# A change to a kernel

A Trainium2 kernel in raw Bass. Each change is traced through the code before it is run; then its result is given, and at the end why.

## The inputs

From the reference program:

~~~python
D_MODEL = 1024
BATCH = 1
SEQ = 128
DEPTH = 4
DEC_BATCH = 1
DEC_SEQ = 128
PAST_LEN = 128
GRID_W = 64
N_MIXERS = 4
N_LAYERS_FOURIER = (DEPTH + 3) // 4
N_LAYERS_NA = (DEPTH + 2) // 4
N_LAYERS_GMLP = (DEPTH + 1) // 4
N_LAYERS_SSD = DEPTH // 4
N_MOD = 6
EPS = 1e-6
NEG_INF = -1e30
FNET_GROUPS = 8
FNET_GROUP_DIM = D_MODEL // FNET_GROUPS
NA_HEADS = 16
NA_HEAD_DIM = D_MODEL // NA_HEADS
NA_WIN_ROWS_MAX = 8
NA_WIN_COLS = 16
NA_COL_BLOCK = 16
NA_COL_BAND = NA_COL_BLOCK + NA_WIN_COLS
CTX_Q_BLOCK = 128
GMLP_CHUNK = 128
GMLP_DFF = 2 * D_MODEL
GMLP_GROUPS = 8
GMLP_GROUP_DIM = GMLP_DFF // GMLP_GROUPS
SSD_D_INNER = 2 * D_MODEL
SSD_HEAD_DIM = 64
SSD_HEADS = SSD_D_INNER // SSD_HEAD_DIM
SSD_GROUPS = 8
SSD_STATE = 128
SSD_CONV = 4
SSD_CHUNK = 128
SSD_CONV_DIM = SSD_D_INNER + 2 * SSD_GROUPS * SSD_STATE
SSD_PROJ = SSD_D_INNER + SSD_CONV_DIM + 2 * SSD_HEADS
MOE_GROUPS = 4
MOE_EXPERTS_PER_GROUP = 4
MOE_EXPERTS = MOE_GROUPS * MOE_EXPERTS_PER_GROUP
~~~

The reference program's inputs, by name, type and shape:

~~~text
x_prompt: float32 [1, 128, 1024]
x_sample: float32 [1, 128, 1024]
cache_k: float32 [1, 1, 16, 128, 64]
cache_v: float32 [1, 1, 16, 128, 64]
state_ssm_fwd: float32 [1, 1, 32, 64, 128]
state_ssm_bwd: float32 [1, 1, 32, 64, 128]
c: float32 [1, 1024]
c_ctx: float32 [1024]
ada_w: float32 [4, 1024, 6144]
ada_b: float32 [4, 6144]
norm1_g: float32 [4, 1024]
norm2_g: float32 [4, 1024]
final_g: float32 [1024]
fnet_w_o: float32 [1, 1024, 1024]
na_w_qkv: float32 [1, 1024, 3072]
na_w_o: float32 [1, 1024, 1024]
na_rpb: float32 [1, 16, 15, 31]
gmlp_w_in: float32 [1, 1024, 4096]
gmlp_g_v: float32 [1, 2048]
gmlp_w_s: float32 [1, 8, 128, 128]
gmlp_b_s: float32 [1, 8, 128]
gmlp_w_out: float32 [1, 2048, 1024]
ssd_w_in: float32 [1, 1024, 6208]
ssd_conv_w: float32 [1, 4, 4096]
ssd_conv_b: float32 [1, 4096]
ssd_a_log: float32 [1, 2, 32]
ssd_dt_bias: float32 [1, 2, 32]
ssd_d_skip: float32 [1, 32]
ssd_g_norm: float32 [1, 2048]
ssd_w_out: float32 [1, 2048, 1024]
moe_w_gr: float32 [4, 1024, 4]
moe_b_gr: float32 [4, 4]
moe_w_er: float32 [4, 1024, 16]
moe_b_er: float32 [4, 16]
moe_w_gate: float32 [4, 16, 1024, 512]
moe_w_up: float32 [4, 16, 1024, 512]
moe_w_down: float32 [4, 16, 512, 1024]
~~~

## The kernel

This version passes the check below. Parts that the changes do not touch are left out, as marked.

~~~python
import numpy as np
import concourse.bass as bass
from concourse import mybir
from contextlib import ExitStack
FP32 = mybir.dt.float32
ALU = mybir.AluOpType
ACT = mybir.ActivationFunctionType
AX = mybir.AxisListType
P = 128
D = 1024
DC = D // P
S = 2
T = S * P
# ... lines 14 to 16 left out
SLOT_COLS = 512
NMOD = 6
HEADS = 16
HD = 64
E = 16
EG = 4
FF = 512
# ... lines 24 to 35 left out
ROUNDS = 3
ROUND_COLS = NMOD * D // ROUNDS
# ... lines 38 to 56 stand in the diff
    MOE += [f"G{_x}.0", f"G{_x}.1", f"U{_x}.0", f"U{_x}.1"]
# ... lines 58 to 61 left out
AT = {nw: k for k, nw in enumerate(LOADS)}
# ... lines 63 to 69 left out
VEC_COLS = _n
MATS = ["ident", "ones", "t_le", "t_ge", "t_gt", "t_lt", "dft_c", "dft_s", "seq_c", "seq_ns", "na_mask", "iota"]
MAT_AT = {m: i for i, m in enumerate(MATS)}
def build(nc, a, o):
    ctx = ExitStack()
    with ctx:
# ... lines 76 to 80 left out
        hid = sb("hid", [P, S, D])
        xn = sb("xn", [P, S, D])
        at = sb("at", [P, DC, T])
        gate = sb("gate", [P, 2, S, D])
        acc = sb("acc", [P, S, D])
        mats = sb("mats", [P, len(MATS), P])
        vecs = sb("vecs", [P, VEC_COLS])
# ... lines 88 to 95 left out
        first = sb("first", [P, EG])
        stat = sb("stat", [P, 32])
        outtmp = sb("outtmp", [P, 2, SLOT_COLS])
# ... lines 99 to 165 left out
        psum = ctx.enter_context(nc.psum_tensor("psum", [P, 8, 512], FP32))
        ps = [psum[:, i, :] for i in range(8)]
# ... lines 168 to 188 left out
        vecs_in, mats_in, consts_in = sem("vecs_in"), sem("mats_in"), sem("consts_in")
        small_in = {i: sem(f"small_in{i}") for i in (1, 2, 3)}
        cond_ready = sem("cond_ready")
        x_in = sem("x_in")
# ... lines 193 to 195 left out
        turn_mm, mod_ready = sem("turn_mm"), sem("mod_ready")
        finalg_in = sem("finalg_in")
        gsc_ready = sem("gsc_ready")
        gate_mm, gate_ev = sem("gate_mm"), sem("gate_ev")
        sq_done, var_ready, rstd_ready, xn_ready = sem("sq_done"), sem("var_ready"), sem("rstd_ready"), sem("xn_ready")
        tr_mm, at_act, at_dve = sem("tr_mm"), sem("at_act"), sem("at_dve")
        o_mm, h_ready = sem("o_mm"), sem("h_ready")
# ... lines 203 to 210 left out
        y_ev, out_mm = sem("y_ev"), sem("out_mm")
        out_scaled, out_added = sem("out_scaled"), sem("out_added")
        v_go, v_w, v_gu, v_sg, v_act = sem("v_go"), sem("v_w"), sem("v_gu"), sem("v_sg"), sem("v_act")
        v_t, v_t_ev, v_y, v_scaled, v_added = sem("v_t"), sem("v_t_ev"), sem("v_y"), sem("v_scaled"), sem("v_added")
        dve_chain, pool_chain = sem("dve_chain"), sem("pool_chain")
        f1_mm, f1_ev, f2_mm, ft_ready = sem("f1_mm"), sem("f1_ev"), sem("f2_mm"), sem("ft_ready")
# ... lines 217 to 235 left out
        yt_dve = sem("yT_dve_ready")
# ... lines 237 to 242 stand in the diff
            return w[rows0:rows0 + D, cols].rearrange("(c p) n -> p c n", p=P)
# ... lines 244 to 246 left out
        def _(sp):
            def load(k, dst, src):
                if k >= RING:
                    sp.wait_ge(slot_done, k - RING + 1)
                sp.dma_start(dst, src).then_inc(full[k % RING], 16)
            def dense_of(n, w):
                kind, j = w[0], int(w[1:]) if w != "DT" else 0
                if kind == "O":
# ... lines 255 to 258 left out
                    w_out = a["gmlp_w_out"] if n == 2 else a["ssd_w_out"]
# ... lines 260 to 267 stand in the diff
                    else:
                        load(k, slot(k), dense_of(n, w))
                elif w[0] == "A":
# ... lines 271 to 278 left out
                if w == f"D{SPILL_AT - 1}.1":
                    sp.wait_ge(ov_known, n + 1)
                    flag = sp.value_load(ovi[0:1, 0:1], min_val=0, max_val=1)
                    with sp.If(flag > 0):
                        sp.wait_ge(v_go, 1 * n + 1)
                        with sp.Fori(0, E) as e:
                            for q, wn in enumerate(("moe_w_gate", "moe_w_up", "moe_w_down")):
                                if q == 0:
                                    sp.wait_ge(v_y, e * 2 + (33 * n + 1))
                                else:
                                    sp.wait_ge(v_gu, e * 2 + (33 * n + 1 + q))
                                rows = a[wn][l].rearrange("e (c p) n -> e p c n", p=P)[bass.ds(e, 1)]
                                for h in range(2):
                                    c = 4 if q < 2 else 2
                                    dst = spill_w[h].rearrange("p (c n) -> p c n", c=c)
                                    src = rows[:, :, c * h:c * h + c, :].rearrange("o p c n -> p (o c) n")
                                    sp.dma_start(dst, src).then_inc(v_w, 16)
                    with sp.Else():
                        sp.sem_inc(v_w, 96 * E)
# ... lines 298 to 313 stand in the diff
                        pool.wait_ge(h_ready, 8 * n)
# ... lines 315 to 355 left out
            pool.wait_ge(h_ready, 8 * (DEPTH - 1) + 4)
# ... lines 357 to 367 left out
        def _(pe):
            def arrive(k):
                pe.wait_ge(full[k % RING], 16 * (k // RING + 1))
            def dense_chan(k, m, dst, src=at, nk=DC):
                for c in range(nk):
                    last = nc.tensor.matmul(dst, slot(k)[:, c, m * P:(m + 1) * P], src[:, c, :],
                                            start=(c == 0), stop=(c == nk - 1))
                return last
            def dense_tok(k, s, dst, src=at, c0=0, nk=DC, start=True, stop=True, cols=SLOT_COLS, wc0=0):
                for c in range(nk):
                    last = nc.tensor.matmul(dst, src[:, c0 + c, s * P:(s + 1) * P], slot(k)[:, wc0 + c, 0:cols],
# ... lines 379 to 394 stand in the diff
                arrive(k)
                if q == 0 and 3 * l + r:
                    pe.wait_ge(ada_ev, 3 * l + r)
                for c in range(2):
                    for g in range(4):
                        last = nc.tensor.matmul(ps[7][32 * g:32 * g + 32, :], condp[:, 2 * q + c, :],
                                                slot_rows(k)[:, c, g * SLOT_COLS:(g + 1) * SLOT_COLS],
                                                start=(q == 0 and c == 0), stop=False)
                last.then_inc(slot_done, 1)
                if q == QUARTERS - 1:
                    for m in range(4):
                        for g in range(4):
                            hh, i = divmod(l * NMOD * DC + r * 16 + g * 4 + m, 96)
                            last = nc.tensor.matmul(ps[7][32 * g:32 * g + 32, m * P:(m + 1) * P],
                                                    mats[0:96, MAT_AT["ident"], i:i + 1].to_broadcast([96, 32]),
                                                    biasT[0:96, hh, :], start=False, stop=(m == 3))
                    last.then_inc(ada_mm, 1)
            def ada_turned(l, r):
                pe.wait_ge(ada_ev, 3 * l + r + 1)
                if 3 * l + r:
                    pe.wait_ge(mod_ready, 3 * l + r)
                r0, r1 = ((0, P), (64, P), (0, 64))[r]
                g0, g1 = r0 // 32, r1 // 32
                chosen = mats[r0:r1, MAT_AT["ident"], :].rearrange("p (g i) -> p g i", g=4)[:, g0:g1, 0:S]
                turned = bank(6, NMOD * DC, S)[:, r * 16:(r + 1) * 16, :].rearrange("p (g m) s -> p g m s", g=4)
                for m in range(4):
                    last = nc.tensor.matmul(turned[:, g0:g1, m, :], adarow[r0:r1, m * P:(m + 1) * P], chosen, start=True, stop=True)
                last.then_inc(turn_mm, 1)
            def gate_rows(n, which):
                pe.wait_ge(ada_ev, 3 * n + which + 2)
                for s in range(S):
                    for h in range(2):
                        g = 2 * which + h
# ... lines 428 to 439 stand in the diff
                    pe.wait_ge(xn_ready, S * t + s + 1)
                    for h in range(2):
                        for c in range(4):
# ... lines 443 to 448 stand in the diff
                at0 = VEC_AT["ada_b"][0] + 96 * hh
                last = nc.tensor.transpose(bank(5, 2, P)[0:96, hh, :], vecs[:, at0:at0 + 96], mat("ident"))
# ... lines 451 to 453 left out
            for n, l in enumerate(LAYERS):
                if n == 0:
# ... lines 456 to 461 stand in the diff
                if l == 0:
                    def fourier_rows(u):
# ... lines 464 to 466 left out
                        for gi in range(2):
                            last = nc.tensor.matmul(bank(u % 2, 2, 256)[:, gi, :], at[:, 2 * gp + gi, s * P:(s + 1) * P],
                                                    mats[:, MAT_AT["dft_c"]:MAT_AT["dft_c"] + 2, :].rearrange("p a b -> p (a b)"),
                                                    start=True, stop=True)
                        last.then_inc(f1_mm, 1)
                    def fourier_cols(u):
# ... lines 473 to 475 left out
                        for gi in range(2):
                            dst = bank(2 + u % 2, 2, P)[:, gi, :]
                            src = f1[:, u % 2, :].rearrange("p (g x c) -> p g x c", g=2, x=2)
                            nc.tensor.matmul(dst, src[:, gi, 0, :], mat("seq_c"), start=True, stop=False)
                            last = nc.tensor.matmul(dst, src[:, gi, 1, :], mat("seq_ns"), start=False, stop=True)
                        last.then_inc(f2_mm, 1)
                    for u in range(9):
                        if u < 8:
# ... lines 484 to 504 stand in the diff
                        if j < 4:
                            for mh in range(2):
                                u = 2 * j + mh
                                if u >= 4:
                                    pe.wait_ge(qk_ev, u - 3)
                                for m in range(2):
                                    last = dense_chan(k, 2 * mh + m, bank(u % 4, 2, T)[:, m, :])
                                last.then_inc(slot_done if mh else qk_mm, 1)
                        else:
                            for s in range(S):
                                b = 2 * (j - 4) + s
# ... lines 516 to 531 stand in the diff
                        last.then_inc(kt_mm, 1)
# ... lines 533 to 555 left out
                        last.then_inc(t_mm, 1)
# ... lines 557 to 564 stand in the diff
                        for hh in range(2):
                            cols = slice((2 * j + hh) * HD, (2 * j + hh + 1) * HD)
                            dst = ps[6 + u % 2][HD * hh:HD * (hh + 1), 0:P]
                            last = nc.tensor.matmul(dst, vtok[:, s, cols], pT[:, hh * (1 + s), :], start=True, stop=(s == 0))
                            if s:
                                last = nc.tensor.matmul(dst, vctx[:, 0, cols], pT[:, 2 * hh + 1, :], start=False, stop=True)
# ... lines 571 to 578 left out
                            weighted_values(i - 3)
# ... lines 580 to 586 stand in the diff
                        for x in range(2):
# ... lines 588 to 592 left out
                                    last = dense_chan(k, 2 * x + m, bank(u % 4, 2, T)[:, m, :])
# ... lines 594 to 608 stand in the diff
                        if g >= 4:
                            pe.wait_ge(sp_ev, g - 3)
                        for ci in range(2):
                            for s in range(S):
                                c = 2 * g + ci
                                last = nc.tensor.matmul(bank(g % 4, 2, T)[:, ci, s * P:(s + 1) * P],
# ... lines 615 to 621 stand in the diff
                        k = AT[n, f"X{j}"]
                        arrive(k)
                        for x in range(2):
                            u = 2 * j + x
                            if u >= 4:
                                pe.wait_ge(x_cv, u - 3)
# ... lines 628 to 636 stand in the diff
                    for s in range(S):
                        last = dense_tok(k, s, ps[4][:, s * 64:(s + 1) * 64], cols=64)
                    last.then_inc(slot_done, 1)
                    k_z = AT[n, "Z0"]
                    def z_half(j, s, half, dst):
                        last = dense_tok(k_z + j, s, dst, c0=half * DC // 2, wc0=half * DC // 2, nk=DC // 2,
# ... lines 643 to 652 left out
                    for s, d, m in cums:
                        last = nc.tensor.matmul(ps[5][:, s * 64 + d * SH:s * 64 + (d + 1) * SH], mat(m),
# ... lines 655 to 660 stand in the diff
                    def group_inputs(u):
# ... lines 662 to 728 left out
# ... lines 729 to 736 stand in the diff
                pe.wait_ge(at_dve, S * (2 * n + 2))
                pe.wait_ge(gate_ev, 8 * (n + 1))
# ... lines 739 to 745 left out
                for s in range(S):
                    for h in range(2):
# ... lines 748 to 759 stand in the diff
                    for t in range(4):
                        if t >= 2:
                            pe.wait_ge(xg_ev, 4 * G + t - 1)
                        elif g == 1:
                            pe.wait_ge(xg_ev, 4 * G + t - 1)
                        elif g:
# ... lines 766 to 814 left out
                def scatter(g):
                    G = EG * n + g
                    pe.wait_ge(y_ev, PAIRS * n + 2 * g + 2)
                    pe.wait_ge(gt_ev, G + 1)
                    for i in range(4):
                        s, j = divmod(i, 2)
                        b = 4 + (i if g == EG - 1 else i % 2)
                        if g == EG - 1:
                            if i < 2:
                                pe.wait_ge(out_scaled, 4 * (G - 1) + i + 3)
                        elif i < 2:
# ... lines 826 to 833 left out
                def spilled():
# ... lines 835 to 863 left out
# ... lines 864 to 876 stand in the diff
# ... lines 877 to 882 left out
                    elif x:
# ... lines 884 to 896 left out
        def _(act):
            A = nc.scalar.activation
            act.wait_ge(vecs_in, 16)
# ... lines 900 to 903 left out
            def ada_evicted(l, r):
                act.wait_ge(ada_mm, 3 * l + r + 1)
                if 3 * l + r:
                    act.wait_ge(turn_mm, 3 * l + r)
                if r == 0:
                    A(adarow[:, :], ps[7][:, :], ACT.Copy).then_inc(ada_ev, 1)
                elif r == 1:
                    if l:
                        act.wait_ge(gate_mm, 8 * (l - 1) + 4)
                    A(gaterow[0:64, :], ps[7][0:64, :], ACT.Copy)
                    A(adarow[64:P, :], ps[7][64:P, :], ACT.Copy).then_inc(ada_ev, 1)
                else:
                    if l:
                        act.wait_ge(gate_mm, 8 * l)
                    A(adarow[0:64, :], ps[7][0:64, :], ACT.Copy)
                    A(gaterow[64:P, :], ps[7][64:P, :], ACT.Copy).then_inc(ada_ev, 1)
            def gates(n, which):
                for s in range(S):
# ... lines 922 to 928 stand in the diff
                for s in range(S):
                    if t:
                        act.wait_ge(h_ready, 8 * n + ((3, 4)[s] if which else (-2, 0)[s]))
                    A(acc[:, s, :], hid[:, s, :], ACT.Square, accum_out=stat[:, s:s + 1]).then_inc(sq_done, 1)
                    act.wait_ge(var_ready, S * t + s + 1)
                    A(stat[:, 4 + s:5 + s], stat[:, 2 + s:3 + s], ACT.Sqrt).then_inc(rstd_ready, 1)
            def norm_scaled(n, which):
                t = 2 * n + which
                act.wait_ge(gsc_ready, 2 * n + which + 1)
                for s in range(S):
                    act.wait_ge(tr_mm, 4 * t + 2 * s + 1)
                    for c in range(4):
                        last = A(at[:, c, s * P:(s + 1) * P], bank(2 * s, 4, P)[:, c, :], ACT.Identity,
                                 scale=gscs[n % 2][:, which, c, s:s + 1], bias=modts[n % 2][:, 3 * which * DC + c, s:s + 1])
# ... lines 943 to 948 stand in the diff
                        act.wait_ge(f1_mm, u + 1)
# ... lines 950 to 952 left out
                    ada_evicted(0, 1)
                    gates(0, 0)
                elif l == 1:
                    for u in range(8):
                        j, mh = divmod(u, 2)
                        if mh:
                            act.wait_ge(slot_done, AT[n, f"Q{j}"] + 1)
                        else:
                            act.wait_ge(qk_mm, j + 1)
                        if u < 4:
# ... lines 963 to 974 stand in the diff
# ... lines 975 to 982 left out
                        if i >= 2:
# ... lines 984 to 987 left out
# ... lines 988 to 994 stand in the diff
                            act.wait_ge(slot_done, AT[n, f"I{j}"] + 1)
                        else:
                            act.wait_ge(m_mm, j + 1)
                        if j < 4:
# ... lines 999 to 1010 stand in the diff
# ... lines 1011 to 1015 left out
                else:
                    cw, cb = vec("conv_w"), vec("conv_b")
                    for u in range(17):
                        if u < 16:
                            j, x = divmod(u, 2)
                            if x:
                                act.wait_ge(slot_done, AT[n, f"X{j}"] + 1)
                            else:
                                act.wait_ge(x_mm, j + 1)
                            for m in range(2):
                                c = 2 * u + m
# ... lines 1027 to 1034 stand in the diff
                    act.wait_ge(small_in[3], 48)
# ... lines 1036 to 1040 left out
                    def gate_z(j, s, src):
                        if s:
                            act.wait_ge(slot_done, AT[n, f"Z{j}"] + 1)
                        else:
                            act.wait_ge(z_mm, j + 1)
                        A(zs[:, s, j * 512:(j + 1) * 512], src, ACT.Silu).then_inc(z_ev, 1)
# ... lines 1047 to 1098 left out
                        act.wait_ge(st_out[e], 32 * SG // 2)
# ... lines 1100 to 1108 stand in the diff
                    A(rt[:, 2 + 5 * r, :, :], rt[:, 1 + 5 * r, :, :], ACT.Exp).then_inc(rexp, 1)
# ... lines 1110 to 1128 left out
                def spilled():
                    with act.Fori(0, E) as e:
                        for s in range(S):
                            act.wait_ge(v_gu, e * 2 + (33 * n + 2))
                            act.wait_ge(v_act, e * 2 + (33 * n + s + 1))
# ... lines 1134 to 1143 stand in the diff
                    A(sgl[:, 0, :], ps[0][:, :], ACT.Silu).then_inc(sg_ready, 1)
# ... lines 1145 to 1161 left out
        def _(dve):
            V = nc.vector
            count = [0]
            def link(ins):
                count[0] += 1
                ins.then_inc(dve_chain, 1)
                dve.wait_ge(dve_chain, count[0])
            dve.wait_ge(vecs_in, 16)
            dve.wait_ge(mats_in, 16)
            dve.wait_ge(x_in, 32)
            dve.wait_ge(pool_chain, EG)
# ... lines 1173 to 1178 left out
            def norm_scale(t, s):
# ... lines 1180 to 1184 left out
                else:
                    V.tensor_scalar(xn[:, s, :], hid[:, s, :], stat[:, 4 + s:5 + s], None, ALU.mult).then_inc(xn_ready, 1)
# ... lines 1187 to 1196 left out
            def modulation(l, r):
                modt = modts[l % 2]
                dve.wait_ge(turn_mm, 3 * l + r + 1)
                if r == 0 and l >= 2:
                    dve.wait_ge(at_act, S * 2 * (l - 1))
                cols = (slice(0, 16), slice(24, 32), slice(32, 40))[r]
                V.tensor_copy(modt[:, cols, :], bank(6, NMOD * DC, S)[:, cols, :]).then_inc(mod_ready, 1)
                if r != 1:
                    w = r // 2
                    dve.wait_ge(mod_ready, 3 * l + r + 1)
                    g = vec("g1" if w == 0 else "g2")[:, l * DC:(l + 1) * DC]
                    V.scalar_tensor_tensor(gscs[l % 2][:, w, :, :], modt[:, (3 * w + 1) * DC:(3 * w + 2) * DC, :], 1.0,
                                           g.unsqueeze(2).to_broadcast([P, DC, S]), ALU.add, ALU.mult).then_inc(gsc_ready, 1)
            def add_mixer(n, k_last):
                t = 2 * n + 1
                for j in range(2):
                    for s in range(S):
# ... lines 1214 to 1216 left out
                            dve.wait_ge(o_mm, 2 * n + j + 1)
# ... lines 1218 to 1224 stand in the diff
                            dve.wait_ge(h_ready, 8 * n + 3 + s)
                            norm_scale(t, s)
            def first_of_max(vals, m, tmp, onehot, signal=None):
                link(V.tensor_tensor(tmp, vals, m.to_broadcast([P, S, EG]), ALU.is_equal))
                link(V.tensor_tensor(tmp, tmp, first[:, :].unsqueeze(1).to_broadcast([P, S, EG]), ALU.mult))
                link(V.tensor_reduce(m, tmp, AX.X, ALU.max))
# ... lines 1231 to 1287 left out
            for n, l in enumerate(LAYERS):
                if n == 0:
# ... lines 1290 to 1292 left out
                    modulation(0, 0)
                modulate(n, 0)
                if l == 0:
# ... lines 1296 to 1299 left out
                    modulation(0, 1)
                    add_mixer(n, [AT[n, "O0"], AT[n, "O1"]])
                    modulation(0, 2)
# ... lines 1303 to 1309 stand in the diff
                                dve.wait_ge(slot_done, AT[n, f"Q{4 + j}"] + 1)
# ... lines 1311 to 1317 stand in the diff
                    U = S * DC
                    for i in range(U + 4):
                        if i < U:
# ... lines 1321 to 1325 left out
                            V.tensor_reduce(nmax[:, i, :], sc, AX.X, ALU.max, negate=True).then_inc(nm_ready, 1)
# ... lines 1327 to 1337 left out
                            V.tensor_copy(oT[:, j, s * P:(s + 1) * P], ps[6 + v % 2][:, 0:P]).then_inc(ot_ready, 1)
# ... lines 1339 to 1346 stand in the diff
                    for s in range(S):
# ... lines 1348 to 1361 left out
                    add_mixer(n, [AT[n, "O1"], AT[n, "O3"]])
# ... lines 1363 to 1368 stand in the diff
                                c = 2 * u + m
                                x = xbcT[:, c, :].rearrange("p (s t) -> p s t", s=S)
                                src = bank(u % 4, 2, T)[:, m, :].rearrange("p (s t) -> p s t", s=S)
                                last = V.scalar_tensor_tensor(x[:, :, o0:o0 + w], src[:, :, i0:i0 + w], cw[:, tap * 32 + c:tap * 32 + c + 1],
# ... lines 1373 to 1376 left out
                    dve.wait_ge(slot_done, AT[n, "DT"] + 1)
# ... lines 1378 to 1432 left out
                    def group_gated(u):
# ... lines 1434 to 1439 left out
                        if s == 1:
                            for d in range(2):
                                cols = slice(d * 256, (d + 1) * 256)
# ... lines 1443 to 1475 left out
                    add_mixer(n, [AT[n, "O1"], AT[n, "O3"]])
                modulate(n, 1)
# ... lines 1478 to 1486 stand in the diff
                    if PAIRS * n + x:
                        dve.wait_ge(actT_mm, PAIRS * n + x)
                    turned = lambda v: v.rearrange("p (q c) -> p q c", c=FF // P)
                    V.tensor_tensor(actv[:, 0, :].rearrange("p (c q) -> p q c", c=FF // P), turned(sgl[:, 0, :]), turned(ps[1]), ALU.mult)\
                        .then_inc(act_ready, 1)
                def add_rows(g, i):
                    G = EG * n + g
                    s, j = divmod(i, 2)
                    cols = slice(j * 512, (j + 1) * 512)
                    b = 4 + (i if g == EG - 1 else i % 2)
                    dve.wait_ge(out_mm, 4 * G + i + 1)
                    V.tensor_tensor(outtmp[:, j, :], ps[b][:, :], gate[:, 1, s, cols], ALU.mult).then_inc(out_scaled, 1)
                    dve.wait_ge(out_scaled, 4 * G + i + 1)
                    if g:
                        dve.wait_ge(out_added, 4 * (G - 1) - n * 4 + i + 1)
                    last = V.tensor_tensor(hid[:, s, cols], hid[:, s, cols], outtmp[:, j, :], ALU.add)
                    last.then_inc(h_ready if g == EG - 1 else out_added, 1)
# ... lines 1504 to 1546 left out
                dve.wait_ge(h_ready, 8 * n + 6)
# ... lines 1548 to 1550 left out
                dve.wait_ge(h_ready, 8 * (n + 1))
# ... lines 1552 to 1602 left out
~~~

## The check

Each version is built for the chip and then run in the instruction-level simulator with its race detector on. The run must end, and the outputs must be finite and agree with the reference within bounds. A version can fail by a data race, a semaphore race, a deadlock, NaN or inf, wrong values, a read of memory that it has not written, or a refusal by the build. The simulator fills memory that was never written with NaN and refuses most reads of bytes that still belong to an earlier tile.

## Change 1, to the kernel above

~~~diff
--- before.py
+++ after.py
@@ -38,19 +38,21 @@
 QUARTERS = 4
 def ada_names(l, rounds=range(ROUNDS)):
     return [f"A{l}.{r}.{q}" for r in rounds for q in range(QUARTERS)]
-def spread(mains, extra, after):
-    out, left = [], list(extra)
-    for m, count in zip(mains, after):
-        out += [m] + left[:count]
-        left = left[count:]
-    assert not left
+EARLY = 3
+def late_ada(n):
+    rest = ada_names(n, (1, 2))
+    return rest[:EARLY], {0: rest[EARLY:4], 1: rest[4:6], 2: rest[6:8]}
+def mixed(n, mains):
+    head, after = late_ada(n)
+    out = list(head)
+    for j, m in enumerate(mains):
+        out += [m] + after.get(j, [])
     return out
-ADA_AFTER = {1: (2, 2, 2, 2, 2, 2), 2: (2, 1, 2, 1, 2, 1, 2, 1)}
 MIX = [
-    ada_names(0, (0, 1)) + ["O0", "O1"] + ada_names(0, (2,)) + ada_names(1),
-    spread([f"Q{j}" for j in range(6)], ada_names(2), ADA_AFTER[1]) + ["O0", "O1"],
-    spread([f"I{j}" for j in range(8)], ada_names(3), ADA_AFTER[2]) + [f"O{j}" for j in range(4)],
-    [f"X{j}" for j in range(8)] + ["DT"] + [f"Z{j}" for j in range(4)] + [f"O{j}" for j in range(4)],
+    ada_names(0, (0, 1)) + ["O0", "A0.2.0", "A0.2.1", "O1", "A0.2.2", "A0.2.3"] + ada_names(1, (0,)),
+    mixed(1, [f"Q{j}" for j in range(6)]) + ["O0", "O1"] + ada_names(2, (0,)),
+    mixed(2, [f"I{j}" for j in range(8)]) + [f"O{j}" for j in range(4)] + ada_names(3, (0,)),
+    mixed(3, [f"X{j}" for j in range(8)]) + ["DT"] + [f"Z{j}" for j in range(4)] + [f"O{j}" for j in range(4)],
 ]
 MOE = []
 for _x in range(PAIRS):
@@ -237,6 +239,8 @@
         ysq, yvar, yrstd, yn_ready, yt_mm, yt_ev = (sem("y_sq"), sem("y_var"), sem("y_rstd"), sem("yn_ready"),
                                                      sem("yT_mm"), sem("yT_ready"))
         kv_out, fin_ready, fin_out = sem("kv_out"), sem("fin_ready"), sem("fin_out")
+        def out_bank(j, s):
+            return (4 if j == 0 else 2) + s
         def gate_bank(s, h):
             return 4 + 2 * s + h
         def block_of(w, rows0, cols):
@@ -260,8 +264,14 @@
                     return block_of(w_out[0], j % 2 * D, slice(j // 2 * SLOT_COLS, (j // 2 + 1) * SLOT_COLS))
                 src, j = {"Q": (a["na_w_qkv"], j), "I": (a["gmlp_w_in"], j), "X": (a["ssd_w_in"], 4 + j), "Z": (a["ssd_w_in"], j)}[kind]
                 return block_of(src[0], 0, slice(j * SLOT_COLS, (j + 1) * SLOT_COLS))
+            sp.dma_start(vecs[:, :], a["vecs"]).then_inc(vecs_in, 16)
             for k, (n, w) in enumerate(LOADS):
                 l = LAYERS[n]
+                if k == 1:
+                    sp.dma_start(mats[:, :, :], a["mats"]).then_inc(mats_in, 16)
+                if k == 2:
+                    sp.dma_start(hid[:, 0, :], a["x_prompt"][0]).then_inc(x_in, 16)
+                    sp.dma_start(hid[:, 1, :], a["x_sample"][0]).then_inc(x_in, 16)
                 if "." not in w:
                     if w == "DT":
                         load(k, slot(k)[:, :, 0:64], block_of(a["ssd_w_in"][0], 0, slice(2 * D + XBC, 2 * D + XBC + 64)))
@@ -298,16 +308,13 @@
         @block.gpsimd
         def _(pool):
             pool.memset(condp[:, :, :], 0.0).then_inc(condp_zero, 1)
-            pool.dma_start(vecs[:, :], a["vecs"]).then_inc(vecs_in, 16)
-            pool.dma_start(mats[:, :, :], a["mats"]).then_inc(mats_in, 16)
-            pool.dma_start(hid[:, 0, :], a["x_prompt"][0]).then_inc(x_in, 16)
-            pool.dma_start(hid[:, 1, :], a["x_sample"][0]).then_inc(x_in, 16)
+            for j in range(EG):
+                pool.memset(first[:, j:j + 1], float(EG - j)).then_inc(pool_chain, 1)
+            pool.wait_ge(f1_mm, 1)
             pool.dma_start(wr[:, :, :, 0:EG], a["wgr"]).then_inc(consts_in, 16)
             pool.dma_start(wr[:, :, :, EG:NR], a["wer"]).then_inc(consts_in, 16)
             pool.dma_start(rbias[:, :, 0:EG], a["moe_b_gr"].partition_broadcast(P)).then_inc(consts_in, 16)
             pool.dma_start(rbias[:, :, EG:NR], a["moe_b_er"].partition_broadcast(P)).then_inc(consts_in, 16)
-            for j in range(EG):
-                pool.memset(first[:, j:j + 1], float(EG - j)).then_inc(pool_chain, 1)
             for n, l in enumerate(LAYERS):
                 if l in small_in:
                     if n:
@@ -379,16 +386,19 @@
                                             start=(start and c == 0), stop=(stop and c == nk - 1))
                 return last
             def out_proj(n, src, halves):
-                pe.wait_ge(gate_ev, 8 * n + 4)
+                pe.wait_ge(gate_ev, 8 * n + (8 if n in (1, 2) else 4))
                 for j in range(2):
                     for kk in range(halves):
                         k = AT[n, f"O{j * halves + kk}"]
                         arrive(k)
                         for s in range(S):
-                            last = dense_tok(k, s, ps[4 + 2 * j + s][:, :], src, kk * DC, DC, kk == 0, kk == halves - 1)
+                            last = dense_tok(k, s, ps[out_bank(j, s)][:, :], src, kk * DC, DC, kk == 0, kk == halves - 1)
                             if kk == halves - 1 and s == 0:
                                 last.then_inc(o_mm, 1)
                         last.then_inc(slot_done, 1)
+                    if n == 0:
+                        for q in (2 * j, 2 * j + 1):
+                            ada_slot(0, f"A0.2.{q}")
             def ada_slot(n, w):
                 l, r, q = (int(x) for x in w[1:].split("."))
                 k = AT[n, w]
@@ -428,12 +438,22 @@
                         rows = slice(64 * which, 64 * which + 64)
                         nc.tensor.matmul(ps[gate_bank(s, h)][:, :], mats[rows, MAT_AT["ident"], 32 * g + s:32 * g + s + 1].to_broadcast([64, P]),
                                          gaterow[rows, :], start=True, stop=True).then_inc(gate_mm, 1)
-            def both_gates(n):
-                pe.wait_ge(h_ready, 8 * n)
-                gate_rows(n, 0)
-                pe.wait_ge(gate_ev, 8 * n + 4)
-                gate_rows(n, 1)
-                pe.wait_ge(gate_ev, 8 * n + 8)
+            def ada_after(n, j):
+                if j == 1:
+                    ada_turned(n, 1)
+                    pe.wait_ge(h_ready, 8 * n)
+                    pe.wait_ge(mod_ready, 3 * n + 2)
+                    gate_rows(n, 0)
+                if j == 3:
+                    ada_turned(n, 2)
+                    if n < 3:
+                        pe.wait_ge(gate_ev, 8 * n + 4)
+                        pe.wait_ge(mod_ready, 3 * n + 3)
+                        gate_rows(n, 1)
+                if j == 1:
+                    pe.wait_ge(gate_ev, 8 * n + 4)
+                for w in late_ada(n)[1].get(j, []):
+                    ada_slot(n, w)
             def norm_transposes(n, which):
                 t = 2 * n + which
                 for s in range(S):
@@ -443,6 +463,9 @@
                             last = nc.tensor.transpose(bank(2 * s + h, 4, P)[:, c, :],
                                                        xn[:, s, (4 * h + c) * P:(4 * h + c + 1) * P], mat("ident"))
                         last.then_inc(tr_mm, 1)
+                    if n and which == 0:
+                        for w in late_ada(n)[0][s + 1:s + 2]:
+                            ada_slot(n, w)
             pe.wait_ge(vecs_in, 16)
             pe.wait_ge(mats_in, 16)
             for hh in range(2):
@@ -456,6 +479,8 @@
                     for q in range(QUARTERS):
                         ada_slot(0, f"A0.0.{q}")
                     ada_turned(0, 0)
+                else:
+                    ada_slot(n, late_ada(n)[0][0])
                 norm_transposes(n, 0)
                 pe.wait_ge(at_act, S * (2 * n + 1))
                 pe.wait_ge(at_dve, S * (2 * n + 1))
@@ -484,21 +509,14 @@
                             fourier_rows(u)
                         if u >= 1:
                             fourier_cols(u - 1)
-                    for q in range(QUARTERS):
-                        ada_slot(0, f"A0.1.{q}")
+                        if u % 2 and u < 8:
+                            ada_slot(0, f"A0.1.{u // 2}")
                     ada_turned(0, 1)
                     pe.wait_ge(mod_ready, 2)
                     gate_rows(0, 0)
                     pe.wait_ge(ft_ready, 8)
                     out_proj(n, ft, 1)
-                    pe.wait_ge(h_ready, 4)
-                    for q in range(QUARTERS):
-                        ada_slot(0, f"A0.2.{q}")
-                    ada_turned(0, 2)
-                    pe.wait_ge(mod_ready, 3)
-                    gate_rows(0, 1)
                 elif l == 1:
-                    done, turned = 0, 0
                     for j in range(6):
                         k = AT[n, f"Q{j}"]
                         arrive(k)
@@ -516,16 +534,8 @@
                                 pe.wait_ge(qk_ev, 5 + b)
                                 last = dense_tok(k, s, ps[b][:, :])
                                 last.then_inc(slot_done if s else v_mm, 1)
-                        if j == 0:
-                            both_gates(n)
-                        if done // QUARTERS > turned:
-                            ada_turned(n + 1, turned)
-                            turned += 1
-                        for w in ada_names(n + 1)[done:done + ADA_AFTER[n][j]]:
-                            ada_slot(n, w)
-                        done += ADA_AFTER[n][j]
-                    ada_turned(n + 1, 2)
-                    pe.wait_ge(gate_ev, 8 * n + 4)
+                        ada_after(n, j)
+                    pe.wait_ge(gate_ev, 8 * n + 8)
                     for h in range(2):
                         for c in range(4):
                             last = nc.tensor.transpose(bank(4 + h, 4, P)[:, c, :], kT[:, 4 * h + c, 0:P], mat("ident"))
@@ -557,8 +567,6 @@
                     def weighted_values(u):
                         s, j = divmod(u, DC)
                         pe.wait_ge(pt_ready, u + 1)
-                        if u == 0:
-                            pe.wait_ge(mod_ready, 3 * (n + 2))
                         if u >= 2:
                             pe.wait_ge(ot_ready, u - 1)
                         pT = probT[:, u % 2, :].rearrange("p (b q) -> p b q", b=4)
@@ -580,7 +588,6 @@
                     pe.wait_ge(ot_ready, U)
                     out_proj(n, oT, 1)
                 elif l == 2:
-                    done, turned = 0, 0
                     for j in range(8):
                         k = AT[n, f"I{j}"]
                         arrive(k)
@@ -594,15 +601,7 @@
                             else:
                                 last = dense_tok(k, x, ps[u % 4][:, :])
                             last.then_inc(slot_done if x else m_mm, 1)
-                        if j == 0:
-                            both_gates(n)
-                        if done // QUARTERS > turned:
-                            ada_turned(n + 1, turned)
-                            turned += 1
-                        for w in ada_names(n + 1)[done:done + ADA_AFTER[n][j]]:
-                            ada_slot(n, w)
-                        done += ADA_AFTER[n][j]
-                    ada_turned(n + 1, 2)
+                        ada_after(n, j)
                     pe.wait_ge(small_in[2], 32)
                     pe.wait_ge(vn_ready, S)
                     for g in range(SG):
@@ -615,7 +614,6 @@
                                                         vg[:, s, c * P:(c + 1) * P], wsT[:, g, :], start=True, stop=True)
                         last.then_inc(sp_mm, 1)
                     pe.wait_ge(sp_ev, SG)
-                    pe.wait_ge(mod_ready, 3 * (n + 2))
                     out_proj(n, uT, 2)
                 else:
                     for j in range(8):
@@ -628,9 +626,7 @@
                             for m in range(2):
                                 last = dense_chan(k, 2 * x + m, bank(u % 4, 2, T)[:, m, :])
                             last.then_inc(slot_done if x else x_mm, 1)
-                        if j == 0:
-                            pe.wait_ge(h_ready, 8 * n)
-                            gate_rows(n, 0)
+                        ada_after(n, j)
                     k = AT[n, "DT"]
                     arrive(k)
                     pe.wait_ge(gate_ev, 8 * n + 4)
@@ -655,6 +651,7 @@
                                                 adt[:, s, d * SH:(d + 1) * SH], start=True, stop=True)
                     last.then_inc(cum_mm, 1)
                     pe.wait_ge(x_act, 16)
+                    pe.wait_ge(mod_ready, 3 * (n + 1))
                     pe.wait_ge(z_ev, 2)
                     pe.wait_ge(edec_ready, 1)
                     tri = [mat("t_le"), mat("t_ge")]
@@ -729,8 +726,14 @@
                     pe.wait_ge(yt_ev, 6)
                     pe.wait_ge(yt_dve, 2)
                     out_proj(n, xbcT, 2)
+                if 0 < n < 3:
+                    for q in range(3):
+                        ada_slot(n, f"A{n + 1}.0.{q}")
                 norm_transposes(n, 1)
-                if l == 3:
+                if n == 0:
+                    ada_turned(0, 2)
+                    pe.wait_ge(mod_ready, 3)
+                if n in (0, 3):
                     pe.wait_ge(h_ready, 8 * n + 4)
                     gate_rows(n, 1)
                 pe.wait_ge(at_act, S * (2 * n + 2))
@@ -748,12 +751,17 @@
                         for c in range(4):
                             last = nc.tensor.transpose(bank(2 * s + h, 4, P)[:, c, :], at[:, 4 * h + c, s * P:(s + 1) * P], mat("ident"))
                         last.then_inc(tok_mm, 1)
+                if n < 3:
+                    for q in range(0 if n == 0 else 3, QUARTERS):
+                        ada_slot(n, f"A{n + 1}.0.{q}")
                 pe.wait_ge(sel_ready, n + 1)
                 nc.tensor.matmul(bank(5, S + 1, E)[:, 0, :], mat("t_lt"), sel16[:, 0, :], start=True, stop=True)
                 nc.tensor.matmul(bank(5, S + 1, E)[:, 1, :], mat("t_lt"), sel16[:, 1, :], start=True, stop=False)
                 nc.tensor.matmul(bank(5, S + 1, E)[:, 1, :], mat("ones"), sel16[:, 0, :], start=False, stop=True)
                 nc.tensor.matmul(bank(5, S + 1, E)[:, 2, :], mat("ones"), sel16[:, 0, :], start=True, stop=False)
                 nc.tensor.matmul(bank(5, S + 1, E)[:, 2, :], mat("ones"), sel16[:, 1, :], start=False, stop=True).then_inc(pos_mm, 1)
+                if n < 3:
+                    ada_turned(n + 1, 0)
                 def gather(g):
                     G = EG * n + g
                     pe.wait_ge(onehot_ready, G + 1)
@@ -864,13 +872,8 @@
                     pe.wait_ge(v_added, 33 * n + 2 * E + 1)
                 pe.wait_ge(tok_ev, 4 * (n + 1))
                 gather(0)
-                if n == 0:
-                    pe.wait_ge(gate_ev, 8)
-                    for r in range(ROUNDS):
-                        for q in range(QUARTERS):
-                            ada_slot(0, f"A1.{r}.{q}")
-                        ada_turned(1, r)
-                    pe.wait_ge(mod_ready, 6)
+                if n < 3:
+                    pe.wait_ge(mod_ready, 3 * (n + 1) + 1)
                 for x in range(PAIRS):
                     gate_product(x)
                     up_product(x)
@@ -922,7 +925,15 @@
                     for h in range(2):
                         act.wait_ge(gate_mm, 8 * n + 4 * which + 2 * s + h + 1)
                         A(gate[:, which, s, h * 512:(h + 1) * 512], ps[gate_bank(s, h)][:, :], ACT.Copy).then_inc(gate_ev, 1)
-            ada_evicted(0, 0)
+            def late_evicted(n, j):
+                if j == 0:
+                    ada_evicted(n, 1)
+                elif j == 1:
+                    gates(n, 0)
+                elif j == 2:
+                    ada_evicted(n, 2)
+                elif j == 3 and n < 3:
+                    gates(n, 1)
             act.wait_ge(x_in, 32)
             def norm_stats(n, which):
                 t = 2 * n + which
@@ -943,6 +954,8 @@
                     last.then_inc(at_act, 1)
             for n, l in enumerate(LAYERS):
                 norm_stats(n, 0)
+                if n == 0:
+                    ada_evicted(0, 0)
                 norm_scaled(n, 0)
                 if l == 0:
                     for u in range(8):
@@ -963,12 +976,8 @@
                             A(qT[:, 2 * u:2 * u + 2, :], bank(u % 4, 2, T), ACT.Copy, scale=HD ** -0.5).then_inc(qk_ev, 1)
                         else:
                             A(kT[:, 2 * u - 8:2 * u - 6, :], bank(u % 4, 2, T), ACT.Copy).then_inc(qk_ev, 1)
-                        if u == 1:
-                            gates(n, 0)
-                            gates(n, 1)
-                        if mh and sum(ADA_AFTER[n][:j + 1]) % QUARTERS == 0:
-                            ada_evicted(n + 1, sum(ADA_AFTER[n][:j + 1]) // QUARTERS - 1)
-                    ada_evicted(n + 1, 2)
+                        if mh:
+                            late_evicted(n, j)
                     U = S * DC
                     for i in range(U + 2):
                         if i < U:
@@ -988,7 +997,6 @@
                             w = 2 * P * (1 + v // DC)
                             A(probT[:, v % 2, 0:w], ps[4 + v % 2][:, 0:w], ACT.Copy).then_inc(pt_ready, 1)
                 elif l == 2:
-                    rounds = 0
                     for u in range(16):
                         j, x = divmod(u, 2)
                         if x:
@@ -999,12 +1007,8 @@
                             A(uT[:, 2 * u:2 * u + 2, :], bank(u % 4, 2, T), ACT.Gelu_apprx_tanh).then_inc(m_ev, 1)
                         else:
                             A(vg[:, x, (j - 4) * 512:(j - 3) * 512], ps[u % 4][:, :], ACT.Gelu_apprx_tanh).then_inc(m_ev, 1)
-                        if u == 1:
-                            gates(n, 0)
-                            gates(n, 1)
-                        if x and sum(ADA_AFTER[n][:j + 1]) // QUARTERS > rounds:
-                            ada_evicted(n + 1, rounds)
-                            rounds += 1
+                        if x:
+                            late_evicted(n, j)
                     act.wait_ge(m_ev, 16)
                     for s in range(S):
                         A(acc[:, :, :].rearrange("p a b -> p (a b)"), vg[:, s, :], ACT.Square,
@@ -1027,8 +1031,8 @@
                                 last = A(xbcT[:, c, :], bank(u % 4, 2, T)[:, m, :], ACT.Identity,
                                          scale=cw[:, 64 + c:65 + c], bias=cb[:, c:c + 1])
                             last.then_inc(x_b, 1)
-                        if u == 1:
-                            gates(n, 0)
+                        if u < 16 and x:
+                            late_evicted(n, j)
                         if u:
                             act.wait_ge(x_cv, u)
                             A(xbcT[:, 2 * u - 2:2 * u, :], xbcT[:, 2 * u - 2:2 * u, :], ACT.Silu).then_inc(x_act, 1)
@@ -1100,9 +1104,8 @@
                 norm_stats(n, 1)
                 if n == 0:
                     ada_evicted(0, 2)
-                    gates(0, 1)
                 norm_scaled(n, 1)
-                if l == 3:
+                if n in (0, 3):
                     gates(n, 1)
                 for r in range(2):
                     act.wait_ge(rexp_in, 2 * n + r + 1)
@@ -1134,10 +1137,9 @@
                             A(sgl[:, 0, :], ps[s][:, :], ACT.Silu).then_inc(v_sg, 1)
                             act.wait_ge(v_t, e * 2 + (33 * n + s + 2))
                             A(vactT[:, :, :], bank(2, 4, P), ACT.Copy).then_inc(v_t_ev, 1)
+                if n < 3:
+                    ada_evicted(n + 1, 0)
                 gathered(0)
-                if n == 0:
-                    for r in range(ROUNDS):
-                        ada_evicted(1, r)
                 for x in range(PAIRS):
                     act.wait_ge(slot_done, AT[n, f"G{x}.1"] + 1)
                     act.wait_ge(act_ready, PAIRS * n + x)
@@ -1218,7 +1220,7 @@
                         if j == 0 and s == 0:
                             dve.wait_ge(gate_ev, 8 * n + 4)
                         cols = slice(j * 512, (j + 1) * 512)
-                        link(V.tensor_tensor(outtmp[:, s, :], ps[4 + 2 * j + s][:, :], gate[:, 0, s, cols], ALU.mult))
+                        link(V.tensor_tensor(outtmp[:, s, :], ps[out_bank(j, s)][:, :], gate[:, 0, s, cols], ALU.mult))
                         V.tensor_tensor(hid[:, s, cols], hid[:, s, cols], outtmp[:, s, :], ALU.add).then_inc(h_ready, 1)
                         if j == 1:
                             norm_root(t, s)
@@ -1303,7 +1305,8 @@
                 elif l == 1:
                     dve.wait_ge(small_in[1], 48)
                     link(V.tensor_tensor(rpb, rpb, mat("na_mask").unsqueeze(1).to_broadcast([P, HEADS, P]), ALU.add))
-                    modulation(n + 1, 0)
+                    modulation(n, 1)
+                    modulation(n, 2)
                     for j in range(2):
                         for s in range(S):
                             if s:
@@ -1311,7 +1314,6 @@
                             else:
                                 dve.wait_ge(v_mm, j + 1)
                             V.tensor_copy(vtok[:, s, j * 512:(j + 1) * 512], ps[2 * j + s][:, :]).then_inc(v_ev, 1)
-                        modulation(n + 1, j + 1)
                     for h in range(2):
                         dve.wait_ge(kt_mm, h + 1)
                         V.tensor_copy(xn[:, 0, h * 512:(h + 1) * 512], ps[4 + h][:, :]).then_inc(kt_ev, 1)
@@ -1339,8 +1341,8 @@
                     dve.wait_ge(kv_out, 32)
                     add_mixer(n, [AT[n, "O0"], AT[n, "O1"]])
                 elif l == 2:
-                    for r in range(ROUNDS):
-                        modulation(n + 1, r)
+                    modulation(n, 1)
+                    modulation(n, 2)
                     for s in range(S):
                         dve.wait_ge(vsq, s + 1)
                         root_input(6 + s, 8 + s, GDFF, vvar)
@@ -1363,6 +1365,8 @@
                 else:
                     cw = vec("conv_w")
                     for u in range(16):
+                        if u in (2, 6):
+                            modulation(n, u // 4 + 1)
                         dve.wait_ge(x_b, u + 1)
                         for tap, (o0, i0, w) in ((0, (2, 0, P - 2)), (1, (1, 0, P - 1)), (3, (0, 1, P - 1))):
                             for m in range(2):
@@ -1478,9 +1482,8 @@
                 route(n, l)
                 build_onehot(n, 0)
                 spill_known(n)
-                if n == 0:
-                    for r in range(ROUNDS):
-                        modulation(1, r)
+                if n < 3:
+                    modulation(n + 1, 0)
                 def activated(x):
                     dve.wait_ge(sg_ready, PAIRS * n + x + 1)
                     dve.wait_ge(slot_done, AT[n, f"U{x}.1"] + 1)
~~~

### Trace

1. The hunks, in the diff's order.
- MIX is rebuilt: `late_ada`/`mixed` place rounds 1 and 2 of layer n inside layer n, and round 0 of layer n+1 after its O loads. This touches AT, the ring slots and `slot_done`.
- `out_bank`: j=0 maps to banks 4,5 and j=1 to banks 2,3.
- SP takes over the vecs, mats and x loads. Pool runs the `first` memsets first, then waits `f1_mm` 1 before the consts.
- PE `out_proj`: new `gate_ev` count, with A0.2.q slots between the halves.
- PE `both_gates` becomes `ada_after`. `norm_transposes` gains ada slots, and a new `ada_slot(n, late_ada(n)[0][0])` opens each layer n≥1.
- PE layer bodies call `ada_after`. `mod_ready` waits go or move. A{n+1}.0 slots and `ada_turned(n+1, 0)` go around the router.
- ACT: `late_evicted`, with the round 0 eviction moved.
- DVE: the `modulation` calls move, and `add_mixer` reads `out_bank`.

2. Load order against PE order. For n=1, the rest is A1.1.0..3 then A1.2.0..3. The head is A1.1.0..2, and `after` is {0: A1.1.3; 1: A1.2.0,1; 2: A1.2.2,3}. PE runs A1.1.0, then A1.1.1 after the s=0 transposes and A1.1.2 after s=1, then Q0, A1.1.3, Q1, A1.2.0, A1.2.1, Q2, A1.2.2, A1.2.3, Q3 to Q5, O0, O1, A2.0.0..2, and A2.0.3 after `tok_mm`. The list has the same order. Layer 0 gives O0, A0.2.0, A0.2.1, O1, A0.2.2, A0.2.3, A1.0.0..3, which also matches. `slot_done` counts stay aligned with AT.

3. Start-up. DVE waits `vecs_in` 16, `mats_in` 16, `x_in` 32 and `pool_chain` EG. SP issues vecs before k=0, mats at k=1 and x at k=2, all before the ring's reuse wait can matter if RING exceeds 2 (its value is left out). Pool's four memsets precede its `f1_mm` wait, so DVE is not held by Fourier. The consumers of `consts_in` are left out; `wr` and `rbias` are router operands by name. No cycle is visible.

4. Does `out_bank` collide with the second norm's transposes? `norm_transposes(n,1)` writes banks 0,1 for s=0 and 2,3 for s=1. The s=1 writes wait `xn_ready` S*t+2. DVE signals that after the j=1, s=1 add, so both banks 2 and 3 have been read. In layer 0, Fourier columns in banks 2,3 are covered by `ft_ready` 8; in layer 1 `ot_ready` U comes first; in layer 2 `sp_ev` SG does. This closes.

5. Layer 0, bank 7. A0.2.0 has q=0 and waits `ada_ev` 2. `gate_rows(0,0)` also wrote bank 7, and `out_proj` waited `gate_ev` 4. `gate_rows(0,1)` later waits `ada_ev` 3, `mod_ready` 3 and `h_ready` 4, which frees banks 7, 6 and 4/5. A1.0.0 runs after `gate_ev` 8. All of these close.

6. Layer 3, a possible cycle. DVE calls `modulation(3,1)` at u=2 and needs `turn_mm` 11. PE issues that turn after u=3, whose matmuls need no `x_cv`. The turn needs `ada_ev` 11, given by ACT at u=1. PE then needs `mod_ready` 11 and `gate_ev` 28; ACT reaches `gates(3,0)` at u=3 after only `x_cv` 2. At u=6 DVE needs `turn_mm` 12; PE reaches it after u=7, which needs `x_cv` 4, and ACT's eviction at u=5 needs `ada_mm` 12 from j=2. Every wait is met. The bank 6 turn is read before PE's u=15, which needs `x_cv` 12.

7. Layer 1, DVE. `modulation(1,1)` and `modulation(1,2)` come before the v copies. PE needs those copies only after its j loop, while both turns are issued by j=3, and Q0 to Q3 are evicted by ACT. No deadlock. `adarow` and `gaterow` reuse is covered by `turn_mm` 3l+r and `gate_mm` 8(l-1)+4 or 8l.

8. Who last used bank 7 when a layer n≥1 starts? The last scatter, g=EG-1=3, has `b = 4 + (i if g == EG - 1 else i % 2)`, so i=3 writes bank 7. Its reader is DVE: `dve.wait_ge(out_mm, 4 * G + i + 1)` and then `V.tensor_tensor(outtmp[:, j, :], ps[b][:, :], ...)` with b=7. For n=0, G=3, i=3, that is `out_mm` 16, and the read completes at `out_scaled` 16, followed by `h_ready` 8.

9. What does PE run next? For n=1 the new `else` branch calls `ada_slot(1, "A1.1.0")`. Its waits are `arrive(k)`, which is the weight DMA, and, as q==0, `pe.wait_ge(ada_ev, 3 * l + r)` = `ada_ev` 4. ACT gave the fourth `ada_ev` with `ada_evicted(1, 0)`, before `gathered(0)`, so it was met long before. The matmul then writes `ps[7][32 * g:32 * g + 32, :]` with start=True for g=0..3, the whole of bank 7.

10. Could the DMA carry the missing order? The load of A1.1.0 waits only on `slot_done`, incremented by PE slot users, k-RING+1. No increment in it follows the DVE read of bank 7. SP's spill wait on `ov_known` precedes the late pairs and says nothing about scatter 3.

11. Could the tail of PE's MoE hold a wait? Lines 884 to 896 are left out. The printed `scatter` guards only i<2 for g=3, with `out_scaled` 4(G-1)+i+3, which concerns banks 4 and 5. The spill path's `v_added` wait cannot cover a bank 7 scatter issued after it, and SP places the spill inside the D loads, before the last pairs. The earlier kernel put `pe.wait_ge(h_ready, 8 * n)` in `both_gates` before any ada slot or gate in a middle layer. The new text has that wait only in `ada_after` at j==1, after A1.1.0 to A1.1.3.

12. Is the later part of the head ordered? A1.1.1 follows the s=0 transposes, which wait `xn_ready` S*t+1. ACT's s=0 statistic waits `h_ready` 8n-2, so even that does not cover i=3. Only the s=1 transposes imply `h_ready` 8n. `ada_turned(1,1)` on bank 6 comes after those, so bank 6 closes; bank 7 stays open. The Trainium skill's PSUM page says TensorE and VectorE on the same bank and quadrant at once raise a collision, and that the engines do not wait for each other without a semaphore.

13. `ada_turned(n+1,0)` in bank 6 before `gather(0)`: the gather's banks are left out, so that point stays undecided.

14. Weighing. Order, counts and waits hold, and no cycle appears. The first fault met is at the start of layer 1: PE's A1.1.0 matmuls overwrite bank 7 while DVE's read of scatter row 3 is unordered with them. The race detector should report it on any schedule, ahead of any wrong value. The remaining doubt is an unseen wait after the last scatter.

Verdict before the run: it fails with a data race (chance of passing: 10 in 100).

### Result

The version failed with a data race.

~~~text
PsumBankConflict: PSUM bank conflict (core 0): DVE READ(psum) and the earlier PE WRITE(psum) both use PSUM bank 7, partitions 0-31, and nothing orders them: the earlier instruction is PE instruction #900 and engine DVE is only synchronized with PE instructions through #895.
Prior Instruction I-2165 :  PE Matmult out=[dt.float32@psum_set+3584:[[4096, 32], [1, 512]]] in=[dt.float32@ring_set+10240:[[16384, 128], [1, 512]], dt.float32@condT_set+32:[[256, 128], [1, 32]]] start_tensor_calc=False stop_tensor_calc=False tile_size=(128, 32) tile_position=(0, 0) 
Current Instruction I-8734 : DVE TensorTensor wait:S[out_mm]>=16 out=[dt.float32@outtmp_set+512:[[1024, 128], [1, 512]]] in=[dt.float32@psum_set+3584:[[4096, 128], [1, 512]], dt.float32@gate_set+3584:[[4096, 128], [1, 512]]] op=AluOpType.mult  update:S[out_scaled]++1
~~~

## Trying a fix

Steps 8 to 11 found it: `A1.1.0` is the PE matmul writing bank 7, and I-8734 is the DVE read at `out_mm` 16 that signals `out_scaled` 16. PE needs that count, `16 * n`, before the layer-opening slot; waiting there keeps the early slot and its load order.

~~~diff
--- before.py
+++ after.py
@@ -481,4 +481,5 @@
                     ada_turned(0, 0)
                 else:
+                    pe.wait_ge(out_scaled, 16 * n)
                     ada_slot(n, late_ada(n)[0][0])
                 norm_transposes(n, 0)
~~~

Each layer adds 16 to `out_scaled`, all from DVE, so `16 * n` means every scatter row of the previous layer has been read, bank 7 included. DVE needs the already issued scatter matmuls and ACT's s=0 statistic to get there, and neither waits for PE's later work, so no cycle arises. The later head slots follow in PE order. The remaining risk is a second fault in later layers or left-out lines, such as the gather beside bank 6, which the early stop hid. Chance of passing: 82 in 100.

The patched version passed the check.

The run confirms that the new wait orders the opening slot behind the last row's read; the patched version was not run on a chip. The patch cures the fault. It gives up the overlap of A1.1.0 with that row's scaling. A `pe.wait_ge(h_ready, 8 * n)` at the same place would also do, but it waits for the add to `hid` as well.

## Why change 1 failed

The deciding rule is that two engines on the same 32-partition quadrant of one PSUM bank need an order between them. The Trainium skill's PSUM page gives it: accesses that overlap in time raise an error, and a colliding read mostly returns wrong data. Before the change, `pe.wait_ge(h_ready, 8 * n)` in `both_gates` preceded every ada slot of layers 1 and 2. The result on a chip could be wrong, since PE may also overwrite the row before it is read.

The trace in hindsight. The forecast was right. Steps 8 and 9 decided it, and steps 11 and 12 found the moved `h_ready` wait and showed that the s=1 transposes order only what follows them. Their counts 8n-2 and 8n recount correctly.

Steps 10 and 11 rested partly on left-out lines, namely the value of `SPILL_AT` and the tail of PE's MoE. The message settles that doubt, because nothing unseen orders the pair. Step 13 was left open on the gather's banks; the patched version keeps `ada_turned(n + 1, 0)` there and passed, so no race was flagged in that run.

To carry over. When prefetch work moves ahead of the first wait of a loop iteration, list the last uses of its PSUM bank by other engines in the previous iteration, and find the semaphore wait, or chain of waits, that orders each of them before the moved write.
